# A change to a kernel

A Trainium2 kernel in Tile. Each change is traced through the code before it is run; then its result is given, and at the end why.

## The inputs

From the reference program:

~~~python
D_MODEL = 1024
BATCH = 1
SEQ = 256
DEPTH = 1
HEAD_DIM = 64
N_HEADS_A = D_MODEL // (2 * HEAD_DIM)
N_HEADS_B = D_MODEL // (2 * HEAD_DIM)
WIDTH_A = N_HEADS_A * HEAD_DIM
WIDTH_B = N_HEADS_B * HEAD_DIM
MIX_WIDTH = WIDTH_A + WIDTH_B
N_IDX_HEADS = 8
IDX_DIM = 64
TOPK_MAX = 256
D_FF = 2816
N_BUCKETS = 32
MAX_DISTANCE = 128
SPARSE_BLOCK = 32
SB_BLOCK = 128
N_SUBLAYERS = 3
N_MOD = 3 * N_SUBLAYERS
EPS = 1e-6
IN_SIZES = [WIDTH_A, WIDTH_A, WIDTH_A, N_IDX_HEADS * IDX_DIM, IDX_DIM, N_IDX_HEADS,
            WIDTH_B, WIDTH_B, WIDTH_B]
IN_COLS = sum(IN_SIZES)
IN_SPLITS = list(np.cumsum(IN_SIZES)[:-1])
DEPTH_2 = 2
N_A = DEPTH_2 // 2
N_B = DEPTH_2 - N_A
DIFF_HEADS = 8
DIFF_HEAD_DIM = 64
DIFF_V_DIM = 2 * DIFF_HEAD_DIM
DIFF_QK_WIDTH = DIFF_HEADS * 2 * DIFF_HEAD_DIM
DIFF_V_WIDTH = DIFF_HEADS * DIFF_V_DIM
MLA_HEADS = 8
MLA_NOPE = 128
MLA_ROPE = 64
MLA_V = 128
Q_LORA = 384
KV_LORA = 256
D_FF_2 = 4 * D_MODEL
ROPE_THETA = 10000.0
SUBLN_EPS = 1e-5
def setup_inputs(seed=0):
    out = dict(first_inputs(seed))
    for name, value in second_inputs(seed + 1).items():
        if name != "x":
            out[name + "_2"] = value
    return out
def setup_inputs(seed=0):
    import zlib
    import numpy as np
    out = dict(_drawn_inputs(seed))
    spreads = {}
    factors = {'g_out_b': 3.159,
     'attn_norm_g_2': 3.169,
     'lambda_q2_2': 8.0,
     'lambda_k2_2': 6.884,
     'subln_g_2': 4.569,
     'kv_in_norm_g_2': 8.0,
     'kv_norm_g_2': 8.0,
     'q_norm_g_2': 8.0,
     'mlp_norm_g_2': 2.743,
     'final_norm_g_2': 7.879,
     'lambda_q1_2': 6.194,
     'lambda_k1_2': 3.055}
    for name, (base, spread) in spreads.items():
        noise = np.random.default_rng([zlib.crc32(name.encode()), seed]).standard_normal(out[name].shape)
        drawn = base * np.exp(spread * noise) if base else spread * noise
        out[name] = __import__('jax').numpy.asarray(drawn.astype(out[name].dtype))
    for name, factor in factors.items():
        out[name] = (out[name] * factor).astype(out[name].dtype)
    return out
~~~

## The kernel

This version passes the check below. Parts that the changes do not touch are left out, as marked.

~~~python
import math
from contextlib import ExitStack
import numpy as np
import concourse.bass as bass
import concourse.tile as tile
from concourse import mybir
from concourse._compat import with_exitstack
F32 = mybir.dt.float32
F32R = mybir.dt.float32r
BF16 = mybir.dt.bfloat16
AF = mybir.ActivationFunctionType
ALU = mybir.AluOpType
PSUM = bass.MemoryType.PSUM
DRAM = bass.MemoryType.DRAM
P = 128
S = 256
# ... lines 17 to 21 left out
TAKEN = -3.0e38
# ... lines 23 to 27 left out
MLA_SCALE = 192.0 ** -0.5
# ... lines 29 to 64 left out
C_GOUTA = 32
C_GOUTB = 36
C_ATT = 40
C_MLP = 56
C_KVIN = 72
C_KV = 80
C_QN = 82
C_SUB = 85
C_KIDX = 86
C_BADA = 87
# ... lines 75 to 83 stand in the diff
    for m in range(start, M):
        ops.append(("up", m))
        for _ in range(0 if m < lead - 1 else 2 if m > start or not start else 0):
            if d < min(m, M - grp):
                ops.append(("dn", d))
                d += 1
    while d < M - grp:
        ops.append(("dn", d))
        d += 1
    return ops
def plan():
# ... lines 95 to 129 left out
    for i, p in enumerate(mix):
# ... lines 131 to 169 left out
def pack_stream(a):
# ... lines 171 to 175 left out
    o_qa, o_ka, o_va, o_qi, o_ki, _, o_qb, o_kb, o_vb = offs[:9]
    def ktiles(w):
        return w.reshape(w.shape[0] // P, P, w.shape[1]).transpose(1, 0, 2)
    def piece(key):
        n = key[0]
        if n == "ad0":
            _, k, q = key
            w = a["w_ada"][0][512 * q:512 * q + 512]
            w = np.concatenate([w[:, P * k:P * k + P], w[:, D + P * k:D + P * k + P]], axis=1)
# ... lines 185 to 187 left out
        elif n == "f2":
            r = slice(256 * key[1], 256 * key[1] + 256)
            w = np.concatenate([a["w_ffn_gate"][0, 1][r, 0:256], a["w_ffn_up"][0, 1][r, 0:256]], axis=1)
# ... lines 191 to 197 left out
        elif n == "kiva":
            r = slice(P * key[1], P * key[1] + P)
            w = np.concatenate([w_in[r, o_ki:o_ki + 72], w_in[r, o_va:o_va + 512]], axis=1)
# ... lines 201 to 210 left out
        elif n == "dqk":
            _, j, q = key
            w = a["w_qkv_a_2"][0][256 * q:256 * q + 256]
            w = np.concatenate([w[:, 256 * j:256 * j + 256], w[:, 1024 + 256 * j:1024 + 256 * j + 256]], axis=1)
# ... lines 215 to 259 left out
def pack_const():
    out = np.zeros((P, NCONST), np.float32)
# ... lines 262 to 264 left out
    out[:, K_SM:K_SM + P] = np.where(i[:, None] >= i[None, :], NEG, 0.0)
    out[:, K_L:K_L + P] = np.where(i[:, None] >= i[None, :], -1.0, 0.0)
# ... lines 267 to 270 left out
    for t in range(2):
        r = slice(P * t, P * t + P)
        out[:, K_ROPE + P * t:K_ROPE + P * t + P] = np.concatenate([cos[r], cos[r], -sin[r], sin[r]], 1)
# ... lines 274 to 282 left out
def model_kernel(ctx, tc, x, stream, cols, const, rows, bada, relb, onehot, out):
    nc = tc.nc
    act, dve, pool, pe = nc.scalar, nc.vector, nc.gpsimd, nc.tensor
    cp = ctx.enter_context(tc.tile_pool(name="cp", bufs=1))
# ... lines 287 to 300 left out
    def w512(name):
        return wk.tile([P, 512], F32, tag="w512", name=name, bufs=NW)
    def w256(name):
        return wk.tile([P, S], F32, tag="w256", name=name, bufs=NW2)
    def w128(name):
        return wk.tile([P, P], F32, tag="w128", name=name, bufs=NW3)
# ... lines 307 to 317 left out
    def small(n=1):
        return sm.tile([P, 8], F32, tag="sm", name="sm")[:, 0:n]
    def abank():
        return accp.tile([P, 512], F32, tag="acc", name="acc")
    def bank():
        return mmp.tile([P, 512], F32, tag="mm", name="mm")
    def new_n():
        return big(F32R, "nh"), big(F32R, "nl")
    def new_acc():
        return [[abank() for _ in range(2)] for _ in range(2)]
    def tk(t):
        return slice(t * P, (t + 1) * P)
    cl = cp.tile([P, NCOLS], F32, name="cl")
    nc.sync.dma_start(cl, cols)
# ... lines 332 to 338 stand in the diff
    lamin = cp.tile([P, S], F32, name="lamin")
# ... lines 340 to 355 stand in the diff
    nc.sync.dma_start(bz[0:1, :], bada[2:3, :])
# ... lines 357 to 363 stand in the diff
    items, _ = stream_offsets()
    st = {"i": 0, "l": 0, "w": 0, "rel": 0, "lo": "dve", "ahead": AHEAD}
    tiles = {}
    ada_acc = {}
    ada_end = {}
    bg = []
    def load(key, n, off):
        raw = w1k("raw0") if key[0] == "ad0" else rawp.tile([P, RAWC], F32, tag="raw", name="raw")
        nc.sync.dma_start(raw[:, 0:n], stream[off:off + P * n].rearrange("(p w) -> p w", p=P))
        return raw[:, 0:n]
# ... lines 374 to 387 left out
        _, j, k = key
# ... lines 389 to 403 left out
    def pump_one():
# ... lines 405 to 407 left out
        key, n, _ = items[st["i"]]
# ... lines 409 to 421 left out
        act.activation(wh[:, 0:n], raw, AF.Copy)
        c = n * {"dve": 8, "alt": 4, "pool": 0}.get(st["lo"], st["lo"]) // 8
        for e, a, b in ((dve, 0, c), (pool, c, n)):
            m = (a + b + 1) // 2 if b - a > 512 and e is pool else b
            for u, v in ((a, m), (m, b)):
                if v > u:
                    e.tensor_tensor(wl[:, u:v], raw[:, u:v], wh[:, u:v].bitcast(F32), op=ALU.subtract)
# ... lines 429 to 441 left out
        for _ in range(n):
# ... lines 443 to 448 left out
    pending = []
    def tick(rate=2):
# ... lines 451 to 453 left out
        while pending and rate and pending[0][0]():
            g = pending.pop(0)[1]
# ... lines 456 to 465 left out
    def mm(o, l, r, start=False):
        pe.matmul(o, l, r, start=start, stop=True, skip_group_check=True)
    def mode_a(o, w, c0, n, k, first):
        (wh, wl), (nh, nl) = w, n
        mm(o, wh[:, c0:c0 + P], nh[:, k, :], start=first)
        mm(o, wh[:, c0:c0 + P], nl[:, k, :])
        mm(o, wl[:, c0:c0 + P], nh[:, k, :])
    def mode_b(os, xh, xl, w, c0, N, first):
        wh, wl = w
        for j, o in enumerate(os):
            mm(o, xh, wh[:, c0 + j * N:c0 + j * N + N], start=first)
        for j, o in enumerate(os):
            mm(o, xh, wl[:, c0 + j * N:c0 + j * N + N])
        for j, o in enumerate(os):
            mm(o, xl, wh[:, c0 + j * N:c0 + j * N + N])
    def down(acc, x_, w, first):
        for t in range(2):
            mode_b(acc[t], x_[0][:, tk(t)], x_[1][:, tk(t)], w, 0, 512, first)
    class Tail:
# ... lines 485 to 488 left out
        def one(self, j, t, nn, part=slice(0, 512), own=None):
            x_, (wh, wl) = self.xs[j], self.ws[j]
            c = slice(512 * nn + part.start, 512 * nn + part.stop)
            o = (self.acc[t][nn] if own is None else own)[:, part]
            mm(o, x_[0][:, tk(t)], wh[:, c], start=own is not None and j == 0)
            mm(o, x_[0][:, tk(t)], wl[:, c])
            mm(o, x_[1][:, tk(t)], wh[:, c])
# ... lines 496 to 510 left out
    def square_sum(p_, n, acc_, scale=None):
        act.activation(junk(p_.shape[-1]), p_, AF.Square, scale=1.0 / math.sqrt(n) if scale is None else scale,
                       accum_out=acc_)
    def inv_rms(ss, eps=EPS):
        v = small()
# ... lines 516 to 519 left out
        r = small()
        rsqrt(r, v)
        return r
    def rms_of(parts, n, eps=EPS):
        ss = small(len(parts))
        for i, p_ in enumerate(parts):
            square_sum(p_, n, ss[:, i:i + 1])
# ... lines 527 to 529 left out
    def transposes(src, n):
        tp = bank()
        for j in range(n):
            pe.transpose(tp[:, j * P:(j + 1) * P], src[:, j * P:(j + 1) * P], ident)
        return tp
    def gsplit(dh, dl, tp, g):
        act.activation(dh, tp, AF.Copy, scale=g)
        dve.scalar_tensor_tensor(dl, tp, g, dh.bitcast(F32), op0=ALU.mult, op1=ALU.subtract)
    def gsplits(dh, dl, tp, gcol):
        nb = dh.shape[1]
        for j in range(nb):
            act.activation(dh[:, j, :], tp[:, j * P:(j + 1) * P], AF.Copy, scale=cl[:, gcol + j:gcol + j + 1])
        for j in range(nb):
            dve.scalar_tensor_tensor(dl[:, j, :], tp[:, j * P:(j + 1) * P], cl[:, gcol + j:gcol + j + 1],
                                     dh[:, j, :].bitcast(F32), op0=ALU.mult, op1=ALU.subtract)
    def mod(i, k, y2, tp, on_act):
        a, b = ac_a[:, i, k:k + 1], ac_b[:, i, k:k + 1]
        if on_act:
            act.activation(y2, tp, AF.Identity, scale=a, bias=b)
        else:
            dve.tensor_scalar(y2, tp, a, b, op0=ALU.mult, op1=ALU.add)
    def evac_gain(n, t, hf, tp, gcol):
        gsplits(n[0][:, 4 * hf:4 * hf + 4, tk(t)], n[1][:, 4 * hf:4 * hf + 4, tk(t)], tp, gcol + 4 * hf)
    class Post:
        def __init__(self, acc, G, t):
            self.acc, self.G, self.t = acc[t], G, t
            self.ss, self.u = small(2), [None, None]
        def sq(self, nn):
            square_sum(self.acc[nn], D, self.ss[:, nn:nn + 1])
        def u_(self, nn):
            self.u[nn] = w512("u")
# ... lines 561 to 569 left out
    class Pre1:
        def __init__(self, i, n, t):
            self.i, self.n, self.t, self.ss = i, n, t, small(2)
# ... lines 573 to 577 left out
        def yy(self, hf, on_act):
            self.y[hf] = w512("y")
            if on_act:
                act.activation(self.y[hf], half(self.t, hf), AF.Copy, scale=self.r)
# ... lines 582 to 585 left out
        def M(self, a=0, b=8):
            if a == 0:
                self.y2 = [w512("y2").rearrange("p (a b) -> p a b", a=4) for _ in range(2)]
            for k in range(a, b):
                mod(self.i, k, self.y2[k // 4][:, k % 4, :], self.tp[k // 4][:, k % 4 * P:k % 4 * P + P], k >= 4)
        def E(self, hf, eng):
            dh, dl = (x_[:, 4 * hf:4 * hf + 4, tk(self.t)] for x_ in self.n)
            act.activation(dh, self.y2[hf], AF.Copy)
            eng.tensor_tensor(dl, self.y2[hf], dh.bitcast(F32), op=ALU.subtract)
# ... lines 595 to 643 left out
    def enter_block2(tail, add, pres, first, stats=None, early=0, each=(0, 0, 0)):
        def T(t, hf):
            return transposes(half(t, hf), 4)
        def E(t, hf, tp, i=0):
# ... lines 648 to 690 left out
        def e11(pre):
            for n_, g in pre:
                for i in range(2):
                    k = slice(4 + 2 * i, 6 + 2 * i)
                    gsplits(n_[0][:, k, tk(1)], n_[1][:, k, tk(1)], last[i], g + 4 + 2 * i)
# ... lines 696 to 722 left out
    sc = cp.tile([P, 8], F32, name="sc")
    act.activation(sc, cl[:, C_C:C_C + 8], AF.Silu)
    ac_a = cp.tile([P, 3, 8], F32, name="ac_a")
    ac_b = cp.tile([P, 3, 8], F32, name="ac_b")
    bp1 = cp.tile([P, 72], F32, name="bp1")
    G = {}
    def ada_columns(j, a):
        for _ in range(4 if j == 3 else 2):
            yield
        ps = bank()
        for k in range(8):
            mm(ps[:, 2 * k:2 * k + 1], a[:, k * P:(k + 1) * P], ones[:, 0:1], start=(k == 0))
# ... lines 735 to 738 left out
        else:
            tmp = small(8)
            dve.tensor_tensor(tmp, v, bp1[:, 8 * j:8 * j + 8], op=ALU.add)
            dve.tensor_tensor(ac_a[:, i, :], tmp, cl[:, C_GPRE + 8 * i:C_GPRE + 8 * i + 8], op=ALU.mult)
    def ada_gate(j, a):
        i = j // 3
        gp = w1k("gp")
        nc.sync.dma_start(gp, rows[:, 1024 * i:1024 * i + 1024].broadcast_to([P, 1024]))
        if j in GSP:
            yield
            ah, al = (wk.tile([P, D], F32R, tag="w1k", name=x_, bufs=NW1) for x_ in ("ah", "al"))
            act.activation(ah, a, AF.Copy)
            (pool if GSP[j] else dve).tensor_tensor(al, a, ah.bitcast(F32), op=ALU.subtract)
        for _ in range(4):
            yield
        g = wk.tile([P, D], F32, tag="G", name="G", bufs=1)
        for n in range(2):
            c = slice(n * 512, (n + 1) * 512)
            ps = bank()
            if j in GSP:
                mm(ps, onesr, ah[:, c], start=True)
                mm(ps, onesr, al[:, c])
            else:
                mm(ps, ones, a[:, c], start=True)
# ... lines 763 to 768 left out
    def swiglu(ps, fh, fl):
# ... lines 770 to 772 left out
        def split():
            act.activation(fh, sg, AF.Copy)
            dve.tensor_tensor(fl, sg, fh.bitcast(F32), op=ALU.subtract)
        return split
    class Ffn2:
        def __init__(self, n):
            self.n, self.ps, self.F, self.sg = n, [None, None], {}, [None, None]
        def mul(self, t, qs):
            if self.ps[t] is None:
                self.ps[t] = bank()
# ... lines 783 to 793 left out
        def out(self, t):
# ... lines 795 to 799 left out
            for m in range(2):
                act.activation(F[m][0][:, tk(t)], tp[:, m * P:(m + 1) * P], AF.Copy)
            for m in range(2):
                dve.tensor_tensor(F[m][1][:, tk(t)], tp[:, m * P:(m + 1) * P], F[m][0][:, tk(t)].bitcast(F32),
                                  op=ALU.subtract)
    def ffn_steps(f, n, start, F, acc, ps0=None):
        for op, m in ffn_seq(NFF, start, GRP):
            if op == "up":
                ps = ps0 if m == start and ps0 is not None else bank()
# ... lines 809 to 824 left out
    def start_ffn():
# ... lines 826 to 828 left out
        ss = [small(2) for _ in range(2)]
# ... lines 830 to 833 left out
        for t in range(2):
            r = inv_rms(ss[t])
            ys = [w512("y") for _ in range(2)]
            for hf in range(2):
                if t:
                    act.activation(ys[hf], half(t, hf), AF.Copy, scale=r)
                else:
                    dve.tensor_scalar(ys[hf], half(t, hf), r, None, op0=ALU.mult)
            tps += [transposes(ys[hf], 4) for hf in range(2)]
        pump_one()
        pump_one()
        for i, tp in enumerate(tps):
            act.activation(yT[:, 4 * (i % 2):4 * (i % 2) + 4, tk(i // 2)], tp.rearrange("p (a b) -> p a b", a=4), AF.Copy)
        acc = [abank() for _ in range(4)] + [bank() for _ in range(M0 - 4)]
        red = [None]
        def reduce_():
            ps = red[0] = bank()
            for i in range(2):
                a = ada_acc["a"][i]
                mm(ps[:, 0:1], a[:, 0:P], ones[:, 0:1], start=(i == 0))
                mm(ps[:, 2:3], a[:, P:2 * P], ones[:, 0:1])
        def modulated(k):
# ... lines 856 to 860 left out
            act.activation(y2, yT[:, k, :], AF.Identity, scale=ac_a[:, 0, k:k + 1], bias=ac_b[:, 0, k:k + 1])
            act.activation(n[0][:, k, :], y2, AF.Copy)
            dve.tensor_tensor(n[1][:, k, :], y2, n[0][:, k, :].bitcast(F32), op=ALU.subtract)
# ... lines 864 to 893 left out
        ps = bank()
# ... lines 895 to 903 left out
    def mlp(l, tail, add, next_rr):
        n = new_n()
        F = {}
        first_ps = [bank() for _ in range(0)]
# ... lines 908 to 910 left out
        def relu2(m, ps):
            f_tiles(F, m, NFF2)
            rl, ff = w256("rl"), w256("ff")
            act.activation(rl, ps[:, 0:S], AF.Relu)
            dve.tensor_tensor(ff, rl, rl, op=ALU.mult)
            def split():
                act.activation(F[m][0], ff, AF.Copy)
                dve.tensor_tensor(F[m][1], ff, F[m][0].bitcast(F32), op=ALU.subtract)
            return split
        pb = {}
        def chunk(m, ks):
            if m not in pb:
                pb[m] = bank()
# ... lines 924 to 937 left out
        for _ in range(MF):
# ... lines 939 to 941 left out
        for t in range(2):
            r = rms_of([half(t, 0), half(t, 1)], D)
            r2 = cp.tile([P, 1], F32, name=f"r2_{l}_{t}")
# ... lines 945 to 947 left out
        for op, m in ffn_seq(NFF2, 0, GRP, MF):
            if op == "up":
                if m < MF:
                    continue
                ps = bank()
# ... lines 953 to 956 left out
            else:
                down(acc, F[m], weights("dn", l, m), m == 0)
                done()
        st["lo"] = "alt"
        last = range(NFF2 - GRP, NFF2)
        tail = Tail(acc, [weights("dn", l, m) for m in last], [F[m] for m in last], MSP[l])
        def add_out(t, nn, part=slice(0, 512), own=None):
            hs = half(t, nn)[:, part]
            dve.scalar_tensor_tensor(hs, (acc[t][nn] if own is None else own)[:, part], rr[t], hs, op0=ALU.mult, op1=ALU.add)
        return tail, add_out
# ... lines 967 to 974 stand in the diff
        dve.tensor_copy(v, ps[0:8, 0:BIASW])
        scr = dp.tile([8, P, BIASW], F32, name="scr")
        nc.gpsimd.dma_start(scr, v.unsqueeze(1).broadcast_to([8, P, BIASW]))
        for _ in range(6):
            yield
        flat = scr.rearrange("h p u -> h (p u)")[:, 127:127 + P * (BIASW - 1)]
        nc.gpsimd.dma_start(biasT, flat.rearrange("h (p u) -> p h u", u=BIASW - 1)[:, :, 0:S])
    def proj_b(ps, name, n, q, N, per, ts, rel=True):
        w = weights(*name, q)
        for t in ts:
# ... lines 985 to 990 stand in the diff
        nh, nl = n
        A, B = [None, None], [None, None]
        def kiva(k, t):
            w = weights("kiva", k)
            if A[t] is None:
                A[t], B[t] = abank(), abank()
            mode_b([A[t][:, 0:292], B[t][:, 0:292]], nh[:, k, tk(t)], nl[:, k, tk(t)], w, 0, 292, k == 0)
        G5 = G5A
        def mid(a, b):
            for k in range(a, b):
# ... lines 1001 to 1013 left out
        flags = {}
        kiT = cp.tile([P, S], F32, name="kiT")
        wis = [cp.tile([P, 8], F32, name=f"wi{t}") for t in range(2)]
        def keys():
            kd = []
            rs = [rms_of([A[t][:, 0:64]], 64) for t in range(2)]
            for t in range(2):
                dve.tensor_scalar(wis[t], A[t][:, 64:72], WI_SCALE, None, op0=ALU.mult)
                act.activation(va[:, t, 0:220], A[t][:, 72:292], AF.Copy)
                kt = w128("kt")
                for j in range(2):
                    dve.tensor_scalar(kt[:, 64 * j:64 * j + 64], A[t][:, 0:64], rs[t], None, op0=ALU.mult)
                kd.append(kt)
            for t in range(2):
                act.activation(va[:, t, 220:512], B[t][:, 0:292], AF.Copy)
            yield
            tp = bank()
            for t in range(2):
                pe.transpose(tp[:, tk(t)], kd[t], ident)
            act.activation(kiT, tp[:, 0:S], AF.Copy, scale=cl[:, C_KIDX:C_KIDX + 1])
        begin(keys())
        st["rel"] += 8 - G5
        pump()
        qiT = w1k("qiT").rearrange("p (a b) -> p a b", a=4)
        z = [w256("z0"), w256("z1")]
        dve.memset(z[1][:, 0:P], 0.0)
        dve.tensor_copy(z[0][:, 0:P], cmask)
        dve.tensor_copy(z[1][:, P:S], cmask)
# ... lines 1042 to 1054 stand in the diff
                    dve.scalar_tensor_tensor(z[t][:, 0:W], rls[j][:, c0:c0 + W], wis[t][:, 2 * m + j:2 * m + j + 1],
                                             z[t][:, 0:W], op0=ALU.mult, op1=ALU.add)
            if m == 3:
                bg.append(topk())
            return
            yield
        def topk():
            st["lo"] = "pool"
            for i in range(TOPK // 8):
                m8 = [small(8) for _ in range(2)]
                for t in (1, 0):
                    W = P * (t + 1)
                    dve.max(m8[t], z[t][:, 0:W])
                for t in (1, 0):
                    W = P * (t + 1)
                    dve.match_replace(out=z[t][:, 0:W], in_to_replace=m8[t], in_values=z[t][:, 0:W], imm_value=TAKEN)
                if i % TR == TR - 1:
                    yield
            st["lo"] = "alt"
            yield
            for t in (1, 0):
                W = P * (t + 1)
                sel = w256("sel")
                dve.tensor_scalar(sel[:, 0:W], z[t][:, 0:W], TAKEN, NEG, op0=ALU.not_equal, op1=ALU.mult)
                if t == 1:
                    dve.tensor_copy(selb[t][:, 0:P], sel[:, 0:P])
                dve.tensor_tensor(selb[t][:, W - P:W], sel[:, W - P:W], cmask, op=ALU.add)
            for _ in range(YS):
                yield
            flags["sel"] = True
        for m in range(4):
            ps = abank() if m else bank()
# ... lines 1087 to 1089 left out
            act.activation(qiT[:, m, :], ps[:, 0:S], AF.Copy)
# ... lines 1091 to 1094 left out
        def mix_out(parts, gcol, d):
            rs = [rms_of(parts[t], 512) for t in range(2)]
            ys = []
            for t in range(2):
                y = w512("yo")
                c = 0
                for p_ in parts[t]:
                    dve.tensor_scalar(y[:, c:c + p_.shape[-1]], p_, rs[t], None, op0=ALU.mult)
                    c += p_.shape[-1]
                ys.append(y)
            yield
            for t in range(2):
                tp = transposes(ys[t], 4)
                gsplits(d[:, 0:4, tk(t)], d[:, 4:8, tk(t)], tp, gcol)
            flags[gcol] = True
        def dsa_pair(m):
# ... lines 1111 to 1124 stand in the diff
                    dve.tensor_tensor_reduce(out=s[:, c], in0=ps[:, c], in1=biasT[:, hd, S - W:S], scale=1.0,
                                             scalar=-3.0e38, op0=ALU.add, op1=ALU.max, accum_out=mx[:, t:t + 1])
                dve.tensor_scalar(nm, mx, -1.0, None, op0=ALU.mult)
                for t, c0, W in BLK:
                    c = slice(c0, c0 + W)
                    act.activation(s[:, c], s[:, c], AF.Exp, bias=nm[:, t:t + 1],
                                   accum_out=rsum[:, 2 * t + j:2 * t + j + 1])
                es.append(s)
            yield
            pTs = []
            for j in range(2):
                tp = transposes(es[j], 3)
                pT = w512("pT")
                act.activation(pT[:, 0:3 * P], tp[:, 0:3 * P], AF.Copy)
                pTs.append(pT)
            yield
            op = bank()
            for j in range(2):
                hd = 2 * m + j
                for i, (t, b) in enumerate(((1, 0), (1, 1), (0, 0))):
                    mm(op[:, (2 * t + j) * 64:(2 * t + j) * 64 + 64], pTs[j][:, i * P:(i + 1) * P],
                       va[:, b, hd * 64:hd * 64 + 64], start=(j == 0 and i == 0))
            rs = small(4)
            dve.reciprocal(rs, rsum)
            for t in range(2):
                dve.tensor_tensor(oa[:, t * 512 + m * P:t * 512 + m * P + P].rearrange("p (a b) -> p a b", a=2),
                                  op[:, tk(t)].rearrange("p (a b) -> p a b", a=2),
                                  rs[:, 2 * t:2 * t + 2].unsqueeze(2).broadcast_to([P, 2, 64]), op=ALU.mult)
            n_done["a"] += 1
            if n_done["a"] == 4:
                flags["da"] = big(F32R, "da")
                bg.append(mix_out([[oa[:, 0:512]], [oa[:, 512:1024]]], C_GOUTA, flags["da"]))
# ... lines 1157 to 1171 stand in the diff
                act.activation(na, zs[j][:, 0:3 * P], AF.Abs)
                act.activation(na, na, AF.Exp, scale=-1.0)
                act.activation(na, na, AF.Ln, bias=1.0)
                dve.scalar_tensor_tensor(sp[:, 0:3 * P], zs[j][:, 0:3 * P], 0.0, na, op0=ALU.max, op1=ALU.add)
                sps.append(sp)
            yield
            for j in range(2):
                ps, sp, hd = zs[j], sps[j], 2 * m + j
                mm(ps[:, 0:S], lneg, sp[:, 0:S])
                mm(ps[:, P:S], nones, sp[:, S:S + P])
                mm(ps[:, S:S + P], lneg, sp[:, S:S + P])
                if hd % 4 == 0:
                    aTs["t"] = big(F32, "aTs").rearrange("p a b -> p (a b)")
                aT = aTs["t"][:, (hd % 4) * 3 * P:(hd % 4) * 3 * P + 3 * P]
                act.activation(aT, ps[:, 0:3 * P], AF.Exp)
                aTs[hd] = aT
        def qk_proj(a, b, m):
            ps = abank()
            qk = w512("qk").rearrange("p (a b) -> p a b", a=2)
            for j, name in enumerate((a, b)):
# ... lines 1192 to 1194 left out
                if j:
                    act.activation(qk[:, 0, :], ps[:, 0:S], AF.Copy, scale=0.125)
                    act.activation(qk[:, 1, :], ps[:, S:2 * S], AF.Copy)
                    flags[a, m] = qk
                done(1)
        for m in range(4):
            pending.append((lambda m=m: flags.get("sel") and ("qa", m) in flags, dsa_pair(m)))
        for m in range(4):
            pending.append((lambda m=m: ("qb", m) in flags, sb_pair(m)))
# ... lines 1204 to 1208 left out
        ps = [abank() for _ in range(2)]
        for q in range(4):
            proj_b(ps, ("vb",), n, q, 512, 2, (0, 1))
            if q == 3:
                for t in range(2):
                    act.activation(vb[:, t, :], ps[t], AF.Copy)
# ... lines 1215 to 1217 left out
        while C_GOUTA not in flags:
            tick()
        da = flags["da"]
        db = big(F32R, "db")
        xs = [(d[:, k, :], d[:, 4 + k, :]) for d in (da, db) for k in range(4)]
        for k in range(2):
            down(acc, xs[k], weights("wout", k), k == 0)
            done()
            if k == 0:
                while 7 not in aTs:
                    tick()
                ops = [bank() for _ in range(2)]
                for hd in range(8):
                    o, aT = ops[hd // 4], aTs[hd]
                    c = slice(hd * 64, hd * 64 + 64)
                    b = hd % 4 * 64
                    mm(o[:, b:b + 64], aT[:, 0:P], vb[:, 0, c], start=(hd % 4 == 0))
                    mm(o[:, S + b:S + b + 64], aT[:, P:S], vb[:, 0, c])
                    mm(o[:, S + b:S + b + 64], aT[:, S:S + P], vb[:, 1, c])
# ... lines 1237 to 1241 left out
    def rope_tabs(t, r, name):
        cs = cp.tile([P, 2, 64], F32, name=name)
        dve.tensor_scalar(cs.rearrange("p a b -> p (a b)"), kc[:, K_ROPE + P * t:K_ROPE + P * t + P], r, None,
                          op0=ALU.mult)
        return cs
    ROPE_E = pool
    EPE = pool
    def rope(o, ps, nh_, cs):
        t1 = w512("t1")[:, 0:64 * nh_].rearrange("p (a b) -> p a b", b=64)
        t2 = w512("t2")[:, 0:64 * nh_].rearrange("p (a b) -> p a b", b=64)
        src = ps.rearrange("p (a b) -> p a b", b=64)
        dve.tensor_tensor(t1, src, cs[:, 0:1, :].broadcast_to([P, nh_, 64]), op=ALU.mult)
        for a, b in ((0, 32), (32, 0)):
            dve.tensor_tensor(t2[:, :, a:a + 32], src[:, :, b:b + 32], cs[:, 1:2, a:a + 32].broadcast_to([P, nh_, 32]),
# ... lines 1256 to 1266 stand in the diff
        d, e = small(2), small(2)
        for i in range(2):
            dve.tensor_tensor_reduce(out=jk, in0=lamin[:, 128 * i:128 * i + 64], in1=lamin[:, 128 * i + 64:128 * i + 128],
                                     scale=1.0, scalar=0.0, op0=ALU.mult, op1=ALU.add, accum_out=d[:, i:i + 1])
        act.activation(e, d, AF.Exp)
        dve.scalar_tensor_tensor(nlam, e[:, 1:2], -LAMBDA_INIT, e[:, 0:1], op0=ALU.add, op1=ALU.subtract)
    def diff_attention(tail, add):
        n = new_n()
        ps0 = [None, None]
        def t0_pieces(qs):
            if ps0[0] is None:
                ps0[0] = abank()
# ... lines 1279 to 1281 left out
        rk = [cp.tile([P, 1], F32, name=f"rd{t}") for t in range(2)]
# ... lines 1283 to 1292 left out
        ps0[1] = abank()
        st["lo"] = "alt"
        flags = {}
        QKs = {}
        oT = []
        def qk_finish(j, ps):
            QK = w1k("QK").rearrange("p (a b) -> p a b", a=4)
            ros = []
            for t in range(2):
                ro = w512("ro")
                rope(ro, ps[t], 8, tabs[t])
                ros.append(ro)
                yield
# ... lines 1306 to 1312 stand in the diff
        def head(hd):
# ... lines 1314 to 1327 stand in the diff
            inv, cf = small(4), small(2)
            dve.reciprocal(inv, su)
            dve.scalar_tensor_tensor(cf, su[:, 0:2], nlam, inv[:, 2:4], op0=ALU.mult, op1=ALU.mult)
            for t, c0, W in BLK:
                cc = slice(c0, c0 + W)
                dve.scalar_tensor_tensor(e[0][:, cc], e[1][:, cc], cf[:, t:t + 1], e[0][:, cc], op0=ALU.mult, op1=ALU.add)
            for _ in range(YH[1]):
                yield
            tp = transposes(e[0], 3)
            aT = w512("aT3")
            act.activation(aT[:, 0:3 * P], tp[:, 0:3 * P], AF.Copy)
            for _ in range(YH[2]):
                yield
            while ("v", hd // 4) not in flags:
                yield
            op = bank()
            ec = slice(hd * P, (hd + 1) * P)
            mm(op[:, 0:P], aT[:, S:S + P], v[:, 0, ec], start=True)
            mm(op[:, P:S], aT[:, 0:P], v[:, 0, ec])
            mm(op[:, P:S], aT[:, P:S], v[:, 1, ec])
            rsm, ss, va_, r, rf = small(2), small(2), small(2), small(2), small(2)
            dve.tensor_scalar(rsm, inv[:, 0:2], 1.0 / math.sqrt(128.0), None, op0=ALU.mult)
            for t in range(2):
                square_sum(op[:, tk(t)], 128, ss[:, t:t + 1], scale=rsm[:, t:t + 1])
            EPE.tensor_scalar(va_, ss, SUBLN_EPS, None, op0=ALU.add)
            rsqrt(r, va_)
            for _ in range(YH[4]):
                yield
            dve.scalar_tensor_tensor(rf, r, 1.0 - LAMBDA_INIT, inv[:, 0:2], op0=ALU.mult, op1=ALU.mult)
            ys = []
            for t in range(2):
                y = w128("yd")
                dve.tensor_scalar(y, op[:, tk(t)], rf[:, t:t + 1], None, op0=ALU.mult)
                ys.append(y)
            for _ in range(YH[3]):
                yield
            tp = bank()
            for t in range(2):
                pe.transpose(tp[:, tk(t)], ys[t], ident)
            gsplit(oT[0][:, hd, :], oT[1][:, hd, :], tp[:, 0:S], cl[:, C_SUB:C_SUB + 1])
            flags["o", hd] = True
        for hd in range(8):
            pending.append((lambda hd=hd: hd // 2 in QKs, head_lazy(head, hd)))
# ... lines 1371 to 1375 left out
        oT.extend(new_n())
        v = big(F32, "v10").rearrange("p (t a) b -> p t (a b)", t=2)
        for part in ("v0", "qk1", "qk2", "qk3", "v1"):
            j = int(part[-1])
            ps = [abank() for _ in range(2)]
            for q in range(4):
                proj_b(ps, ("d" + part[:-1], j), n, q, 512, 2, (0, 1))
                if q == 3:
                    if part[0] == "v":
                        for t in range(2):
                            act.activation(v[:, t, 512 * j:512 * j + 512], ps[t], AF.Copy, scale=rk[t])
                        flags["v", j] = True
# ... lines 1388 to 1390 left out
        return attention_out("woa", oT, flags)
    def head_lazy(f, hd):
        g = f(hd)
        yield from g
    def attention_out(name, oT, flags):
        acc = new_acc()
        xs = [(oT[0][:, k, :], oT[1][:, k, :]) for k in range(8)]
        for k in range(8 - GRPO):
            while ("o", k) not in flags:
# ... lines 1400 to 1402 left out
        while ("o", 6) not in flags:
            tick(1)
        tail = Tail(acc, [weights(name, k) for k in range(8 - GRPO, 8)], xs[8 - GRPO:], 0, 0)
        for t in range(2):
            if ("o", 7) not in flags:
                tail.go(t, 0, 0, GRPO - 1)
                tick(1)
        while ("o", 7) not in flags:
# ... lines 1411 to 1415 left out
    def latent_attention(tail, add):
        n2, n1 = new_n(), new_n()
        kps = []
        def kv_down(qs):
            if not kps:
                kps.extend(abank() for _ in range(2))
            for q in qs:
                proj_b(kps, ("wdkv",), n2, q, 320, 2, (0, 1))
        def kv_rest():
# ... lines 1425 to 1428 left out
            vh = small(2)
# ... lines 1430 to 1434 left out
        stats = small(4)
        ev = cp.tile([P, 2], F32, name="ev")
        rm = cp.tile([P, 2], F32, name="rm")
        enter_block2(tail, add, [(n2, C_KVIN), (n1, C_ATT + 8)], [lambda: kv_down((0, 1)), kv_rest], stats, MLE)
        flags = {}
        krT = cp.tile([P, S], F32, name="krT")
        def lora(ps, nb, gcol, name, extra=None):
            d = big(F32R, name)
            cs, ss, v_, r = [], small(2), small(2), small(2)
# ... lines 1444 to 1447 left out
            for t in range(2):
                c = w512("c")[:, 0:nb * P]
# ... lines 1450 to 1453 left out
            for _ in range(3 if extra else 2):
                yield
            for t in range(2):
                tp = transposes(cs[t], nb)
                gsplits(d[:, 0:nb, tk(t)], d[:, 4:4 + nb, tk(t)], tp, gcol)
            flags[name] = (d[:, 0:nb, :], d[:, 4:4 + nb, :])
            if extra:
                yield
                extra[1]()
        krs = []
        def kr_a():
            tabs.extend(rope_tabs(t, rm[:, t:t + 1], f"ropb{t}") for t in range(2))
            for t in range(2):
                kr = w128("kr")
# ... lines 1468 to 1470 left out
        def kr_b():
            tp = bank()
            for t in range(2):
                pe.transpose(tp[:, tk(t)], krs[t], ident)
            act.activation(krT, tp[:, 0:S], AF.Copy)
# ... lines 1476 to 1482 left out
        qps = [abank() for _ in range(2)]
# ... lines 1484 to 1488 left out
        while "ckv" not in flags:
            tick()
        ckv = flags["ckv"]
        v = big(F32, "v10").rearrange("p (t a) b -> p t (a b)", t=2)
        vps = [[abank(), abank()], [bank(), bank()]]
        for k in range(2):
            down(vps, (ckv[0][:, k, :], ckv[1][:, k, :]), weights("ukvv", k), k == 0)
            if k == 1:
                for t in range(2):
                    for j in range(2):
                        act.activation(v[:, t, j * 512:(j + 1) * 512], vps[t][j], AF.Copy)
            done()
        knT = big(F32, "knT")
        def k_nope(q):
            w = weights("ukn", q)
            for i in range(2):
                ps = abank()
# ... lines 1506 to 1508 left out
                hd = 4 * q + 2 * i
                act.activation(knT[:, hd:hd + 2, :], ps.rearrange("p (a b) -> p a b", a=2), AF.Copy)
            flags["kn", q] = True
            done(1)
        k_nope(0)
        while "cq" not in flags:
            tick(1)
        cq = flags["cq"]
        qrT = w1k("qrT").rearrange("p (a b) -> p a b", a=4)
        qnT = big(F32, "qnT")
        ps = [abank() for _ in range(2)]
        tq = [kc[:, K_ROPE + P * t:K_ROPE + P * t + P].rearrange("p (a b) -> p a b", a=2) for t in range(2)]
        def q_rope():
            ros = []
            for t in range(2):
                ro = w512("ro")
                rope(ro, ps[t], 8, tq[t])
                ros.append(ro)
            yield
# ... lines 1528 to 1534 stand in the diff
            for k in ((0, 1), (2,))[i]:
                for t in range(2):
                    mode_b([ps[t]], cq[0][:, k, tk(t)], cq[1][:, k, tk(t)], w, 512 * (k % 2), 512, k == 0)
            if i == 1:
# ... lines 1539 to 1589 stand in the diff
        q_nope(1)
        k_nope(1)
        q_nope(2)
        q_nope(3)
        return attention_out("wob", oT, flags)
    n, F, ps = start_ffn()
    biasT = big(F32, "biasT")
    bg.append(position_bias(biasT))
    acc = new_acc()
    tail = ffn_steps(0, n, M0, F, acc, ps)
# ... lines 1600 to 1610 left out
    def f2_out():
        yield
# ... lines 1613 to 1623 left out
    tail, add = diff_attention(tail, add_post)
    tail, add = mlp(0, tail, add, None)
    tail, add = latent_attention(tail, add)
    tail, add = mlp(1, tail, add, None)
    fg = w1k("fg")
    nc.gpsimd.dma_start(fg, rows[:, 3072:4096].broadcast_to([P, 1024]))
    ss = small(2)
    ahead = slice(0, LASTA)
# ... lines 1632 to 1637 left out
    for nn in range(2):
        o = w512("fo")
        c = slice(nn * 512, (nn + 1) * 512)
        dve.scalar_tensor_tensor(o, half(0, nn), r, fg[:, c], op0=ALU.mult, op1=ALU.mult)
        nc.sync.dma_start(out[tk(0), c], o)
    ss = small(3)
    hg = [w512("hg") for _ in range(2)]
    own = bank()
    for i, (nn, part) in enumerate(((0, slice(0, 512)), (1, ahead), (1, slice(LASTA, 512)))):
        c = slice(512 * nn + part.start, 512 * nn + part.stop)
# ... lines 1648 to 1657 left out
    s01 = small()
    dve.tensor_tensor(s01, ss[:, 0:1], ss[:, 1:2], op=ALU.add)
    v = small()
    dve.tensor_scalar(v, s01, ss[:, 2:3], EPS, op0=ALU.add, op1=ALU.add)
    r = small()
    rsqrt(r, v)
    o = [w512("fo") for _ in range(2)]
    act.activation(o[0], hg[0], AF.Copy, scale=r)
    nc.scalar.dma_start(out[tk(1), 0:512], o[0])
    dve.tensor_scalar(o[1], hg[1], r, None, op0=ALU.mult)
    nc.sync.dma_start(out[tk(1), 512:1024], o[1])
def kernel(**inputs):
# ... lines 1670 to 1672 left out
    rows = np.concatenate([a["g_post"].reshape(1, -1), a["final_norm_g_2"].reshape(1, -1)]
                          + [a[k].reshape(1, -1) for k in ("lambda_q1_2", "lambda_k1_2", "lambda_q2_2", "lambda_k2_2")],
                          axis=1)
# ... lines 1676 to 1692 left out
~~~

## The check

Each version is built for the chip and then run in the instruction-level simulator with its race detector on. The run must end, and the outputs must be finite and agree with the reference within bounds. A version can fail by a data race, a semaphore race, a deadlock, NaN or inf, wrong values, a read of memory that it has not written, or a refusal by the build. The simulator fills memory that was never written with NaN and refuses most reads of bytes that still belong to an earlier tile. Tile gives a tile its slot at its first write; tiles of one tag take their slots in the order in which the code first writes them, while other ready work may be reordered; a deadlock over slots is found when the kernel is built. The race detector takes semaphore waits and drains, with what follows from them, as order. Queue order serves between TensorE's matmuls and transposes, except in the row-tile case below; on another engine it does not order a compute instruction's write after an earlier compute instruction's read, whatever the distance. It also counts as data races, when nothing orders them, two engines on one PSUM bank and 32-partition quadrant, reads included; two matmuls from different row tiles of one tiling mode into one bank and quadrant; and two Pool instructions in which different Q7 cores both read or both write the same 16 partitions, the cores being counted from each operand's start partition. A wait on an engine's compute instruction covers its earlier compute instructions. Most reads of SBUF or PSUM bytes last written under another tensor's name are refused, padding included.

## Change 1, to the kernel above

~~~diff
--- before.py
+++ after.py
@@ -75,9 +75,10 @@
 NCOLS = 160
 K_ID = 0
 K_CM = 128
-K_SM = 256
-K_L = 384
-K_ROPE = 512
+K_L = 256
+K_ROPE = 384
+NKEPT = 640
+K_SM = 640
 NCONST = 768
 def ffn_seq(M, start, grp, lead=0):
     ops, d = [], 0
@@ -332,7 +333,7 @@
     h = [cp.tile([P, D], F32, name=f"h{t}") for t in range(2)]
     for i in range(2):
         nc.sync.dma_start(h[0][:, 512 * i:512 * i + 512], x[tk(0), 512 * i:512 * i + 512])
-    kc = cp.tile([P, NCONST], F32, name="kc")
+    kc = cp.tile([P, NKEPT], F32, name="kc")
     nc.scalar.dma_start(kc[:, 0:P], const[:, 0:P])
     for i in range(2):
         nc.sync.dma_start(h[1][:, 512 * i:512 * i + 512], x[tk(1), 512 * i:512 * i + 512])
@@ -340,16 +341,15 @@
     ident = kc[:, K_ID:K_ID + P]
     cmask = kc[:, K_CM:K_CM + P]
     lneg = kc[:, K_L:K_L + P]
-    ones = cp.tile([P, P], F32, name="ones")
-    pool.memset(ones, 1.0)
     onesr = cp.tile([P, P], F32R, name="onesr")
-    pool.tensor_copy(onesr, ones)
+    pool.memset(onesr, 1.0)
+    ones = onesr.bitcast(F32)
     nones = cp.tile([P, P], F32, name="nones")
     pool.memset(nones, -1.0)
     nhalf = cp.tile([P, 4], F32, name="nhalf")
     pool.memset(nhalf, -0.5)
     identb = cp.tile([P, P], BF16, name="identb")
-    cmaskb = cp.tile([P, P], BF16, name="cmaskb")
+    cmaskw = cp.tile([P, 3 * P], F32, name="cmaskw")
     smaskb = cp.tile([P, P], BF16, name="smaskb")
     bz = cp.tile([P, D], F32, name="bz")
     pool.memset(bz, 0.0)
@@ -357,7 +357,7 @@
     rb = cp.tile([32, 8], F32, name="rb")
     oh = w512("oh")[0:32, 0:BIASW]
     def late_constants():
-        nc.scalar.dma_start(kc[:, P:NCONST], const[:, P:NCONST])
+        nc.scalar.dma_start(kc[:, P:NKEPT], const[:, P:NKEPT])
         nc.gpsimd.dma_start(rb, relb)
         nc.gpsimd.dma_start(oh, onehot)
         nc.gpsimd.dma_start(lamin, rows[:, 4096:4352].broadcast_to([P, S]))
@@ -967,8 +967,13 @@
     def position_bias(biasT):
         for _ in range(12):
             yield
-        for d, s_ in ((identb, ident), (cmaskb, cmask), (smaskb, kc[:, K_SM:K_SM + P])):
+        sm_ = w128("smask")
+        nc.scalar.dma_start(sm_, const[:, K_SM:K_SM + P])
+        for d, s_ in ((identb, ident), (smaskb, sm_)):
             pool.tensor_copy(d, s_)
+        pool.memset(cmaskw[:, 0:P], 0.0)
+        for i in (1, 2):
+            pool.tensor_scalar(cmaskw[:, i * P:(i + 1) * P], cmask, -1.0, None, op0=ALU.mult)
         ps = bank()
         mm(ps[0:8, 0:BIASW], rb, oh, start=True)
         v = w512("biasv")[0:8, 0:BIASW]
@@ -985,6 +990,10 @@
             for kk in range(per):
                 k = per * q + kk
                 mode_b([ps[t][:, 0:N]], n[0][:, k, tk(t)], n[1][:, k, tk(t)], w, N * kk, N, k == 0)
+    def half_rows(pss, f, start):
+        for t, c0, W in BLK:
+            for j in range(2):
+                mm(pss[j][:, c0:c0 + W], *f(slice(64 * j, 64 * j + 64), t, W), start=start and t == 1)
     BLK = ((1, 0, S), (0, S, P))
     def mixers(tail, acc0, biasT):
         n = new_n()
@@ -1042,13 +1051,11 @@
         selb = [cp.tile([P, S], BF16, name=f"selb{t}") for t in range(2)]
         def scores(m):
             rls = []
+            pss = [bank() for _ in range(2)]
+            half_rows(pss, lambda pr, t, W: (qiT[pr, m, tk(t)], kiT[pr, 0:W]), True)
             for j in range(2):
-                pr = slice(64 * j, 64 * j + 64)
-                ps = bank()
-                for t, c0, W in BLK:
-                    mm(ps[:, c0:c0 + W], qiT[pr, m, tk(t)], kiT[pr, 0:W], start=(t == 1))
                 rl = w512("rl")
-                act.activation(rl[:, 0:3 * P], ps[:, 0:3 * P], AF.Relu)
+                act.activation(rl[:, 0:3 * P], pss[j][:, 0:3 * P], AF.Relu)
                 rls.append(rl)
             for j in range(2):
                 for t, c0, W in BLK:
@@ -1111,14 +1118,15 @@
             qk = flags["qa", m]
             rsum = small(4)
             es = []
+            pss = [abank() for _ in range(2)]
+            for j in range(2):
+                for t, c0, W in BLK:
+                    mm(pss[j][:, c0:c0 + W], identb, selb[t][:, 0:W], start=(t == 1))
+            half_rows(pss, lambda pr, t, W: (qk[pr, 0, tk(t)], qk[pr, 1, 0:W]), False)
             for j in range(2):
                 hd = 2 * m + j
-                pr = slice(64 * j, 64 * j + 64)
-                ps = abank()
+                ps = pss[j]
                 s = w512("s")
-                for t, c0, W in BLK:
-                    mm(ps[:, c0:c0 + W], identb, selb[t][:, 0:W], start=(t == 1))
-                    mm(ps[:, c0:c0 + W], qk[pr, 0, tk(t)], qk[pr, 1, 0:W])
                 mx, nm = small(2), small(2)
                 for t, c0, W in BLK:
                     c = slice(c0, c0 + W)
@@ -1157,15 +1165,14 @@
         aTs = {}
         def sb_pair(m):
             qk = flags["qb", m]
-            zs = []
-            for j in range(2):
-                pr = slice(64 * j, 64 * j + 64)
-                ps = bank()
+            zs = [bank() for _ in range(2)]
+            for ps in zs:
                 mm(ps[:, 0:P], identb, smaskb, start=True)
                 mm(ps[:, S:S + P], identb, smaskb)
-                mm(ps[:, 0:S], qk[pr, 1, 0:P], qk[pr, 0, 0:S])
-                mm(ps[:, S:S + P], qk[pr, 1, P:S], qk[pr, 0, P:S])
-                zs.append(ps)
+            for a, b in ((0, S), (P, S)):
+                for j, ps in enumerate(zs):
+                    pr = slice(64 * j, 64 * j + 64)
+                    mm(ps[:, 2 * a:2 * a + b - a], qk[pr, 1, a:a + P], qk[pr, 0, a:b])
             sps = []
             for j in range(2):
                 na, sp = w512("na")[:, 0:3 * P], w512("sp")
@@ -1256,11 +1263,12 @@
                               op=ALU.mult)
         ROPE_E.tensor_tensor(o.rearrange("p (a b) -> p a b", b=64), t1, t2, op=ALU.add)
     def softmax_bank(s, ps, su):
-        nm = small(2)
+        mn = small(2)
         for t, c0, W in BLK:
-            dve.tensor_reduce(nm[:, t:t + 1], ps[:, c0:c0 + W], axis=mybir.AxisListType.X, op=ALU.max, negate=True)
+            dve.tensor_tensor_reduce(out=s[:, c0:c0 + W], in0=ps[:, c0:c0 + W], in1=cmaskw[:, c0:c0 + W], scale=1.0,
+                                     scalar=3.0e38, op0=ALU.add, op1=ALU.min, accum_out=mn[:, t:t + 1])
         for t, c0, W in BLK:
-            act.activation(s[:, c0:c0 + W], ps[:, c0:c0 + W], AF.Exp, bias=nm[:, t:t + 1], accum_out=su[t])
+            act.activation(s[:, c0:c0 + W], s[:, c0:c0 + W], AF.Exp, bias=mn[:, t:t + 1], scale=-1.0, accum_out=su[t])
     nlam = cp.tile([P, 1], F32, name="nlam")
     def lambdas():
         jk = w128("ljk")[:, 0:64]
@@ -1306,7 +1314,7 @@
             yield
             for t in range(2):
                 tp = transposes(ros[t], 4).rearrange("p (a b) -> p a b", a=4)
-                act.activation(QK[:, 0:2, tk(t)], tp[:, 0:2, :], AF.Copy, scale=0.125)
+                act.activation(QK[:, 0:2, tk(t)], tp[:, 0:2, :], AF.Copy, scale=-0.125)
                 act.activation(QK[:, 2:4, tk(t)], tp[:, 2:4, :], AF.Copy)
             yield
             QKs[j] = QK
@@ -1314,14 +1322,11 @@
             QK, c = QKs[hd // 2], hd % 2
             su = small(4)
             e = []
+            pss = [bank() for _ in range(2)]
+            half_rows(pss, lambda pr, t, W: (QK[pr, c, tk(t)], QK[pr, 2 + c, 0:W]), True)
             for j in range(2):
-                pr = slice(64 * j, 64 * j + 64)
-                ps = bank()
                 s = w512("s")
-                for t, c0, W in BLK:
-                    mm(ps[:, c0:c0 + W], QK[pr, c, tk(t)], QK[pr, 2 + c, 0:W], start=(t == 1))
-                    mm(ps[:, c0 + W - P:c0 + W], identb, cmaskb)
-                softmax_bank(s, ps, [su[:, 2 * j + t:2 * j + t + 1] for t in range(2)])
+                softmax_bank(s, pss[j], [su[:, 2 * j + t:2 * j + t + 1] for t in range(2)])
                 e.append(s)
             for _ in range(YH[0]):
                 yield
@@ -1528,7 +1533,7 @@
             yield
             for t in range(2):
                 tp = transposes(ros[t], 4)
-                act.activation(qrT[:, :, tk(t)], tp.rearrange("p (a b) -> p a b", a=4), AF.Copy, scale=MLA_SCALE)
+                act.activation(qrT[:, :, tk(t)], tp.rearrange("p (a b) -> p a b", a=4), AF.Copy, scale=-MLA_SCALE)
             flags["qr"] = True
         for i in range(2):
             w = weights("uqr", i)
@@ -1539,51 +1544,55 @@
                 bg.append(q_rope())
             done(1)
         oT = new_n()
-        def head(hd):
-            pr = slice(64 * (hd % 2), 64 * (hd % 2) + 64)
-            su = small(2)
-            lg = bank()
-            s = w512("s")
-            for t, c0, W in BLK:
-                mm(lg[:, c0:c0 + W], qnT[:, hd, tk(t)], knT[:, hd, 0:W], start=(t == 1))
-                mm(lg[:, c0 + W - P:c0 + W], identb, cmaskb)
-            for t, c0, W in BLK:
-                mm(lg[:, c0:c0 + W], qrT[pr, hd // 2, tk(t)], krT[pr, 0:W])
-            softmax_bank(s, lg, [su[:, t:t + 1] for t in range(2)])
-            yield
-            tp = transposes(s, 3)
-            aT = w512("aT3")
-            act.activation(aT[:, 0:3 * P], tp[:, 0:3 * P], AF.Copy)
-            rs = small(2)
+        def pair(m):
+            su = small(4)
+            lgs = [bank() for _ in range(2)]
+            for j in range(2):
+                for t, c0, W in BLK:
+                    mm(lgs[j][:, c0:c0 + W], qnT[:, 2 * m + j, tk(t)], knT[:, 2 * m + j, 0:W], start=(t == 1))
+            half_rows(lgs, lambda pr, t, W: (qrT[pr, m, tk(t)], krT[pr, 0:W]), False)
+            es = []
+            for j in range(2):
+                s = w512("s")
+                softmax_bank(s, lgs[j], [su[:, 2 * j + t:2 * j + t + 1] for t in range(2)])
+                es.append(s)
+            yield
+            aTs = []
+            for j in range(2):
+                tp = transposes(es[j], 3)
+                aT = w512("aT3")
+                act.activation(aT[:, 0:3 * P], tp[:, 0:3 * P], AF.Copy)
+                aTs.append(aT)
+            rs = small(4)
             dve.reciprocal(rs, su)
             yield
             op = bank()
-            ec = slice(hd * P, (hd + 1) * P)
-            mm(op[:, 0:P], aT[:, S:S + P], v[:, 0, ec], start=True)
-            mm(op[:, P:S], aT[:, 0:P], v[:, 0, ec])
-            mm(op[:, P:S], aT[:, P:S], v[:, 1, ec])
-            ys = []
-            for t in range(2):
-                y = w128("ym")
-                dve.tensor_scalar(y, op[:, tk(t)], rs[:, t:t + 1], None, op0=ALU.mult)
-                ys.append(y)
-            yield
-            tp = bank()
-            for t in range(2):
-                pe.transpose(tp[:, tk(t)], ys[t], ident)
-            act.activation(oT[0][:, hd, :], tp[:, 0:S], AF.Copy)
-            dve.tensor_tensor(oT[1][:, hd, :], tp[:, 0:S], oT[0][:, hd, :].bitcast(F32), op=ALU.subtract)
-            flags["o", hd] = True
-        for hd in range(8):
-            pending.append((lambda hd=hd: "qr" in flags and ("qn", hd // 2) in flags and ("kn", hd // 4) in flags,
-                            head_lazy(head, hd)))
+            for j, aT in enumerate(aTs):
+                ec = slice((2 * m + j) * P, (2 * m + j + 1) * P)
+                o = op[:, j * S:(j + 1) * S]
+                mm(o[:, 0:P], aT[:, S:S + P], v[:, 0, ec], start=(j == 0))
+                mm(o[:, P:S], aT[:, 0:P], v[:, 0, ec])
+                mm(o[:, P:S], aT[:, P:S], v[:, 1, ec])
+            y = w512("ym")
+            dve.tensor_tensor(y.rearrange("p (a b) -> p a b", b=P), op.rearrange("p (a b) -> p a b", b=P),
+                              rs.unsqueeze(2).broadcast_to([P, 4, P]), op=ALU.mult)
+            yield
+            tp = transposes(y, 4)
+            tv = tp.rearrange("p (a b) -> p a b", a=2)
+            act.activation(oT[0][:, 2 * m:2 * m + 2, :], tv, AF.Copy)
+            dve.tensor_tensor(oT[1][:, 2 * m:2 * m + 2, :], tv, oT[0][:, 2 * m:2 * m + 2, :].bitcast(F32), op=ALU.subtract)
+            for j in range(2):
+                flags["o", 2 * m + j] = True
+        for m in range(4):
+            pending.append((lambda m=m: "qr" in flags and ("qn", m) in flags and ("kn", m // 2) in flags,
+                            head_lazy(pair, m)))
         def q_nope(q):
             w = weights("uqn", q)
             p_ = abank()
             for j in range(2):
                 for k in range(3):
                     mode_a(p_[:, j * S:(j + 1) * S], w, (3 * j + k) * P, cq, k, k == 0 and j == 0)
-            act.activation(qnT[:, 2 * q:2 * q + 2, :], p_.rearrange("p (a b) -> p a b", a=2), AF.Copy, scale=MLA_SCALE)
+            act.activation(qnT[:, 2 * q:2 * q + 2, :], p_.rearrange("p (a b) -> p a b", a=2), AF.Copy, scale=-MLA_SCALE)
             flags["qn", q] = True
             done(2)
         q_nope(0)
~~~

### Trace

1. Hunks in order.
 - Constants: `K_L=256`, `K_ROPE=384`, `NKEPT=640`, `K_SM=640`.
 - `kc` becomes 640 columns, and its late load stops at 640.
 - `onesr` is written by a Pool memset; `ones` becomes its F32 bitcast.
 - `cmaskb` (bf16, 128 columns) gives way to `cmaskw` (F32, 384 columns).
 - `position_bias`: the strict mask goes through a w128 tile; `cmaskw` is filled on Pool.
 - New `half_rows` alternates two 64-row matmuls over two banks; used in `scores`, `dsa_pair`, `head`, `pair`. `sb_pair` is interleaved by hand.
 - `softmax_bank`: a VectorE add-and-min into `s`, then Exp with scale -1.
 - Query scales are negated in three places.
 - `head(hd)` of the latent block becomes `pair(m)`, with `rs` of 4 columns, one full `op` bank and a w512 `ym`.

2. Constants. Does each reader find its columns? `pack_const` writes through `K_SM`, `K_L` and `K_ROPE`. Rope t=0 fills 384:512 and t=1 fills 512:640, so `kc` ends exactly at `NKEPT`. `const[:, K_SM:K_SM + P]` is 640:768 of 768. `lneg` reads 256:384, written by the late DMA of 128:640. All kept columns are loaded under the name `kc`.

3. `sm_` is written in full by the ACT-queue DMA and then copied by Pool to `smaskb`. Tile tracks the RAW dependency and puts in the completion wait. Its w128 slot is freed by that copy, which needs nothing later.

4. `onesr`. Is `pool.memset(onesr, 1.0)` legal? The tile is SBUF, 4 bytes per element, and Pool memset into SBUF is an ordinary operation. 1.0 is exact in any rounded form. The Trainium skill does not say whether memset takes float32r; the value and memory are unobjectionable, so this remains a builder risk. `ah.bitcast(F32)` on a whole tile is already used in `ada_gate`, so the method exists for tiles. `ones[:, 0:1]` slices the view, and the bytes come from `onesr` itself, so no other tensor's name is involved.

5. `cmaskw`. Columns 0:128 are 0, while 128:256 and 256:384 are `-cmask`. All 384 are written, by three Pool instructions over disjoint bytes, all starting at partition 0, so each core keeps its own partitions. `BLK` t=1 takes 0:256, with the diagonal block in 128:256; t=0 takes 256:384, all diagonal. This matches the former masks at `c0 + W - P`: 128 for t=1 and 256 for t=0.

6. Signs in `softmax_bank`. `ps` now holds the negated logits: `-0.125` sits on QK 0:2 only, while 2:4 (keys) stay positive. In the latent block both parts, `qrT` and `qnT`, carry `-MLA_SCALE`, and `knT` and `krT` are positive. Then s = -logit + (-mask), which is huge positive where masked; `mn` is its minimum, the negated maximum; Exp(-s + mn) = exp(logit - max). Masked entries go to 0. Initial value 3.0e38 is neutral for min. The instruction has one PSUM input and one SBUF input, within the limit of one PSUM tensor for VectorE given by the Trainium skill (PSUM). The same instruction shape stands in `dsa_pair`, whose `s` is likewise used afterwards. `s` is written over 0:384, all that Exp and the three transposes read.

7. `half_rows` and accumulation bits. `scores`: t=1, j=0 starts bank 0 over 0:256; t=1, j=1 starts bank 1; then t=0 writes 256:384 without start, onto cleared bits. The Trainium skill (PSUM) says that `first_mm` clears the whole bank's bits, and that a later write without it overwrites there. Correct in each bank.

8. `dsa_pair`: identity matmuls come first in both banks, t=1 with start and then t=0; `half_rows(..., False)` then adds. Both banks are complete before VectorE reads. `sb_pair`: start on 0:128, then 256:384; for (0,256) the output is 0:256, adding on 0:128 and overwriting 128:256; for (128,256) the output is `2*a`=256 to 384, with keys 128:256 and queries 128:256. These equal the removed operands.

9. Do two row tiles meet in one bank? Row tile 0 writes only `pss[0]` and row tile 64 only `pss[1]`. The full-height identity or `qnT` matmul in the same bank is of another tiling mode, shares rows with the half and is earlier in the queue. A later owner of the bank first waits for the VectorE or ScalarE reader, which waited for TensorE. No conflict is found.

10. Slots for pairs of banks. `head` takes two mm banks and empties both before its first yield; so do `scores` and `pair`. `dsa_pair` takes two acc banks, also emptied before its yield; `vb` holds two and `qk_proj` one. `new_acc` is held as four at once by `down`, so at least four exist and 2+2 fits. `acc` of the output projection gets slots only at its first `down`, after `C_GOUTA`. mm banks of the `pair` stages are emptied within each segment.

11. w512 slots in `pair`: two `s` over one yield, two `aT3` over the next, one `ym` over the third. `dsa_pair` already carries two `s`, then two `pT`, with `qk` beside them. The value of `NW` and parts of `tick` are left out, so an exact bound cannot be formed.

12. `pair`, m=0 and m=3. `su[:, 2j+t]`; `op` block 2j+t: `o[:, 0:P]` uses `aT[:, S:S+P]` (t=0), `o[:, P:S]` the two t=1 blocks. Start only at j=0's first matmul; the rest find clear bits, and the second on `P:S` adds. `rs` of 4 broadcasts in the same order. `transposes(y, 4)` gives head j over 256 tokens, shape [128,2,256], matching `oT[0][:, 2m:2m+2, :]`; m=3 writes 6:8. Readiness: `("qn", m)` covers heads 2m and 2m+1, and `("kn", m//2)` covers 4·(m//2) onward. Correct.

13. `attention_out` in the latent block: flags 6 and 7 now arrive together. `if ("o", 7) not in flags` is skipped, a path the code already provides for; what follows is left out.

14. Space: -512 (`kc`), -512 (`ones`), -256 (`cmaskb`), +1536 (`cmaskw`) = +256 bytes per partition. No total can be formed; growth is small.

15. Weighing. No certain fault appears on the printed lines. The riskiest new access is the pair of row tiles in flight together, closed by `pss[j][:, c0:c0 + W]`, which gives each its own bank. Remaining doubts are the float32r memset (build), w512 slots (deadlock) and 256 bytes. The forecast is a pass.

Verdict before the run: it passes the check (chance of passing: 79 in 100).

### Result

The version was refused by the build.

~~~text
AssertionError: memset: ap has dtype dt.float32r, which MEMSET cannot write (the compiler back end fails NEFF generation with NCC_IXCG864, an ISA check); memset a float32 bitcast of the access pattern instead, ap.bitcast(dt.float32), which fills it with the constant's float32 bits (a float32r matmul truncates the low 12 mantissa bits of whatever the tile holds)
  line 1699, in kernel: model_kernel(tc, *args)
  line 345, in model_kernel: pool.memset(onesr, 1.0)
~~~

## Trying a fix

Step 4 of the trace named this risk. `onesr` is F32R, so `pool.memset(onesr, 1.0)` hands MEMSET the dtype dt.float32r, which the build refuses at line 345. The repair fills the same bytes through the float32 view `ones`; the other printed memsets write F32 tiles.

~~~diff
--- before.py
+++ after.py
@@ -343,6 +343,6 @@
     lneg = kc[:, K_L:K_L + P]
     onesr = cp.tile([P, P], F32R, name="onesr")
-    pool.memset(onesr, 1.0)
     ones = onesr.bitcast(F32)
+    pool.memset(ones, 1.0)
     nones = cp.tile([P, P], F32, name="nones")
     pool.memset(nones, -1.0)
~~~

The memset now sees float32, and 1.0 has only zero bits in the low 12 of its mantissa, so truncation in the float32r matmul changes nothing. The bytes stay in one tile, and no space is added. A build rule on who may produce a float32r operand is the small new risk. The larger one is a fault that the early stop hid, such as a w512 slot deadlock or the 256 added bytes per partition. A pass remains likely. Chance of passing: 80 in 100.

The patched version passed the check.

The pass confirms that the float32 view is accepted by the build, that matmuls reading `onesr` after it give right values, and that the slot and space risks of the forecast do not bite; the patched version was not run on a chip. The patch cures the fault for the check, adds no order and gives up nothing: the merged tile stays. No other printed memset needs mending.

## Why change 1 failed

The rule is the build's own: MEMSET may not write a float32r access pattern, while a float32 view of the same bytes may be its target. It comes from the message alone. Before the change the memset went to the separate F32 tile `ones`, and `pool.tensor_copy(onesr, ones)` filled `onesr`; a copy may write float32r here. The change aimed the memset at the F32R tile itself; the merge alone is not the fault, since the patched version keeps it.

On a chip. The build refuses this version, so no program exists and nothing reaches a chip.

The trace in hindsight. Step 4 asked the right question, "Is `pool.memset(onesr, 1.0)` legal?", but weighed memory space, element size and the exactness of 1.0, and left the dtype as "a builder risk". Step 15 carried that risk into a forecast of a pass.

For a memset, legality goes by opcode and dtype, not by width alone. The removed lines took a detour that cost a tile and an instruction, and the printed kernel has no memset on an F32R tile; its printed float32r tiles are filled by `act.activation`, `tensor_tensor` and similar instructions. That was a hint that the direct form is refused, not a proof: the rule itself is printed only in the message.

The point in step 4 that 1.0 is exact holds. The other doubts of step 15, the w512 slots and the 256 bytes, did no harm in the patched version.

To carry over. When a memset targets a float32r access pattern, check whether MEMSET may write that dtype. By the build message it may not: let the memset name a float32 bitcast, or let an instruction that may write float32r fill the tile. With the bitcast, check also what the constant keeps when a float32r matmul truncates the low 12 mantissa bits.
